# Tail of the masked-sum kernel: the hand-over of the row sums from TensorE to VectorE, and the accumulation of the fold and the last block in `t_ps`

A Trainium2 kernel in Tile, reviewed for correctness before it was run.

## The reference

~~~python
import numpy as np
def setup_inputs():
    B, S, D = 8, 8192, 512
    return {
        "x": np.random.randn(B, S, D).astype(np.float32),
        "lengths": np.random.randint(16, S, size=(B,)).astype(np.int64),
        "w": np.random.randn(D, D).astype(np.float32),
    }
def reference(x, lengths, w):
    B, S, D = x.shape
    pos = np.arange(S)[None, :, None]
    mask = (pos < lengths[:, None, None]).astype(np.float32)
    masked = x * mask
    cs = np.cumsum(masked, axis=1)
    midpoints = (lengths // 2).clip(0)
    b_idx = np.arange(B)
    mid_features = cs[b_idx, midpoints, :]
    return np.matmul(mid_features[:, None, :], w).squeeze(1).astype(np.float32)
import numpy as _np_drawn
_drawn = setup_inputs
def setup_inputs():
    _np_drawn.random.seed(118111574)
    return _drawn()
~~~

## The kernel before

This version passed the check below.

~~~python
from contextlib import ExitStack
import concourse.bass as bass
import concourse.tile as tile
from concourse import mybir
from concourse._compat import with_exitstack
F32 = mybir.dt.float32
I32 = mybir.dt.int32
BF16 = mybir.dt.bfloat16
ALU = mybir.AluOpType
ds = bass.ds
P = 128
@with_exitstack
def kernel_body(
    ctx: ExitStack,
    tc: tile.TileContext,
    x: bass.AP,
    lengths: bass.AP,
    w: bass.AP,
    out: bass.AP,
):
    nc = tc.nc
    ctx.enter_context(nc.allow_non_contiguous_dma(reason="lengths"))
    B, S, D = x.shape
    G = 4
    BLK = P * G
    NB = S // 2 // BLK
    NP = 5
    KC = D // P
    PARTS = [(256, 0, 2, 4), (128, 1, 4, 4), (64, 3, 4, 2)]
    WT = B + G * B
    xf = x.rearrange("b s d -> (b s) d")
    lens_words = lengths.tensor.reshape([B]).bitcast(I32).ap().rearrange("(o t) -> o t", o=1)
    ctx.enter_context(
        tc.tile_critical(sync_engine=mybir.EngineType.Pool, no_gpsimd_drain=True)
    )
    def sb(name, shape, dt=F32):
        return ctx.enter_context(nc.sbuf_tensor(name, shape, dt))
    def ps(name, shape):
        return ctx.enter_context(nc.psum_tensor(name, shape, F32))
    def sem(name):
        return tc.alloc_semaphore(name)
    xt = sb("xt", [P, 2, NP, G, D])
    last = sb("last", [P, G, D])
    rem = sb("rem", [P, 2, G, D])
    wt = sb("wt", [P, KC, D])
    lens1 = sb("lens1", [1, 2 * B], I32)
    n_i = sb("n_i", [1, B], I32)
    n_f = sb("n_f", [1, B])
    cut = sb("cut", [1, 1])
    blk_i = sb("blk_i", [1, B + 1], I32)
    ones = sb("ones", [1, P])
    cnt = sb("cnt", [P, B], I32)
    cap = sb("cap", [P, B, G], I32)
    pid = sb("pid", [P, 1], I32)
    m4 = sb("m4", [P, 1], I32)
    sh = sb("sh", [P, 1], I32)
    bits = sb("bits", [P, G], I32)
    thr_i = sb("thr_i", [P, 2], I32)
    thr = sb("thr", [P, G], I32)
    idle = sb("idle", [P, D], BF16)
    table = sb("table", [P, B * (WT + 1)])
    cur = sb("cur", [P, 2, WT])
    zero = sb("zero", [1, P])
    fold_i = sb("fold_i", [P, B], I32)
    fold = sb("fold", [P, B])
    s_sb = sb("s_sb", [P, D])
    t_sb = sb("t_sb", [P, KC, 32])
    o_sb = [sb(f"o_sb{h}", [B, D // 2]) for h in range(2)]
    s_ps = ps("s_ps", [P, D])
    t_ps = ps("t_ps", [P, D])
    o_ps = ps("o_ps", [P, D])
    n_ps = ps("n_ps", [P, D])
    idle_ps = ps("idle_ps", [P, D])
    s_full = [[sem(f"full{q}_{k}") for k in range(NP)] for q in range(2)]
    s_rem = [sem(f"rem{q}") for q in range(2)]
    s_cur = [sem(f"cur{q}") for q in range(2)]
    s_last = [sem(f"last{h}") for h in range(2)]
    s_zero = [sem(f"zero{q}") for q in range(2)]
    s_w, s_len1, s_go, s_out = sem("w"), sem("len1"), sem("go"), sem("out")
    s_pool, s_dve, s_pe = sem("pool"), sem("dve"), sem("pe")
    s_act, s_sum = sem("act"), sem("sum")
    def take(eng, s, n):
        eng.wait_ge(s, n).then_inc(s, -n)
    class Pairs:
        def __init__(self, eng, ready, count):
            self.eng = eng
            self.raw = [eng.alloc_register(f"n_{eng.engine.name}_{i}") for i in range(4)]
            self.t = eng.alloc_register(f"t_{eng.engine.name}")
            self.at = eng.alloc_register(f"pair_{eng.engine.name}")
            eng.reg_mov(self.at, 0)
            eng.wait_ge(ready, count)
            eng.load(self.raw, lens1[:, :4])
        def rows(self, q):
            n = self.raw[2 * q]
            self.eng.reg_alu(self.t, n, 1, ALU.logical_shift_right)
            self.eng.reg_alu(self.t, self.t, 1, ALU.add)
            self.eng.reg_alu(n, self.t, n, ALU.min)
            return n
        def step(self):
            alu, top = self.eng.reg_alu, 2 * B - 4
            alu(self.at, self.at, 4, ALU.add)
            alu(self.at, self.at, top, ALU.min)
            self.eng.load(self.raw, lens1[:, ds(self.eng.snap(self.at, min_val=0, max_val=top), 4)])
    def whole_blocks(eng, n, most, body, k=0):
        if k < most:
            with eng.If_cmp(n, BLK * (k + 1), "IS_GE"):
                body(k)
                whole_blocks(eng, n, most, body, k + 1)
    DVE_SEL, DVE_N, DVE_BLK, DVE_MASK = 1, 5, 10, 31
    DVE_LAST = DVE_MASK + 6
    nc.sync.dma_start(out=lens1[:], in_=lens_words).then_inc(s_len1, 16)
    nc.scalar.dma_start(out=wt[:], in_=w.rearrange("(p kc) d -> p kc d", kc=KC)).then_inc(s_w, 16)
    nc.sync.dma_start(
        out=xt[:, 0, 0], in_=xf[:BLK].rearrange("(p g) d -> p g d", g=G)
    ).then_inc(s_full[0][0], 16)
    block = nc.Block(no_gpsimd_drain=True)
    block.__enter__()
    def rows(eng, at, base, offset, count):
        eng.reg_alu(at, base, offset, ALU.add)
        return xf[ds(eng.snap(at), count)]
    @block.sync
    def _(sp):
        alu = sp.reg_alu
        base, at = sp.alloc_register("sp_base"), sp.alloc_register("sp_at")
        sp.reg_mov(base, 0)
        items = sp.alloc_register("sp_items")
        sp.reg_mov(items, 1)
        until = [[sp.alloc_register(f"until{q}_{k}") for k in range(NP)] for q in range(2)]
        for u in until[0] + until[1]:
            sp.reg_mov(u, 1)
        has_last, last_at = sp.alloc_register("has_last"), sp.alloc_register("last_at")
        sp.reg_mov(has_last, 0)
        sp.reg_mov(last_at, 0)
        least = sp.alloc_register("sp_least")
        sp.reg_mov(least, BLK)
        ns = Pairs(sp, s_len1, 16)
        sp.sem_inc(s_go, 1)
        with sp.Fori(0, B // 2):
            for q in range(2):
                n = ns.rows(q)
                alu(items, items, 1, ALU.add)
                if q == 0:
                    alu(n, n, least, ALU.max)
                    sp.reg_mov(least, 0)
                else:
                    with sp.If_cmp(ns.at, 2 * B - 4, "IS_GE"):
                        alu(has_last, n, 9, ALU.logical_shift_right)
                        alu(has_last, has_last, 1, ALU.min)
                        alu(last_at, has_last, 9, ALU.logical_shift_left)
                        alu(n, n, last_at, ALU.subtract)
                        alu(last_at, n, ~(BLK - 1), ALU.bitwise_and)
                        alu(last_at, last_at, base, ALU.add)
                def load(k):
                    sp.dma_start(
                        out=xt[:, q, k % NP],
                        in_=rows(sp, at, base, k * BLK, BLK).rearrange("(p g) d -> p g d", g=G),
                    ).then_inc(s_full[q][k % NP], 16)
                def load_block(k):
                    sp.wait_ge(s_sum, until[q][k % NP])
                    alu(items, items, 1, ALU.add)
                    sp.reg_mov(until[q][k % NP], items)
                    if (q, k) == (0, 0):
                        with sp.If_cmp(ns.at, 1, "IS_GE"):
                            load(k)
                    else:
                        load(k)
                whole_blocks(sp, n, NB, load_block)
                alu(base, base, S, ALU.add)
            ns.step()
        with sp.If_cmp(has_last, 1, "IS_GE"):
            from_rows = rows(sp, at, last_at, 0, BLK).rearrange("(p g) d -> p g d", g=G)
            for h in range(2):
                sp.dma_start(
                    out=last[:, 2 * h:2 * h + 2], in_=from_rows[:, 2 * h:2 * h + 2]
                ).then_inc(s_last[h], 16)
        sp.wait_ge(s_dve, DVE_LAST)
        sp.dma_start(out=out[:, :D // 2], in_=o_sb[0][:]).then_inc(s_out, 16)
    @block.scalar
    def _(act):
        alu = act.reg_alu
        base, at = act.alloc_register("act_base"), act.alloc_register("act_at")
        act.reg_mov(base, 0)
        items = act.alloc_register("act_items")
        act.reg_mov(items, 1)
        until = [act.alloc_register(f"until_rem{q}") for q in range(2)]
        for u in until:
            act.reg_mov(u, 1)
        least = act.alloc_register("act_least")
        act.reg_mov(least, 1)
        act.memzero(rem[:, 0]).then_inc(s_zero[0], 1)
        ns = Pairs(act, s_go, 1)
        t = ns.t
        with act.Fori(0, B // 2):
            for q in range(2):
                n = ns.rows(q)
                act.wait_ge(s_zero[q], 1)
                act.wait_ge(s_sum, until[q])
                alu(items, items, 1, ALU.add)
                alu(until[q], items, 1, ALU.max)
                alu(t, n, 9, ALU.logical_shift_right)
                if q == 0:
                    alu(t, t, least, ALU.max)
                    act.reg_mov(least, 0)
                alu(items, items, t, ALU.add)
                for count, start, step, g in PARTS:
                    alu(t, n, count, ALU.bitwise_and)
                    with act.If_cmp(t, 1, "IS_GE"):
                        alu(t, n, ~(2 * count - 1), ALU.bitwise_and)
                        act.dma_start(
                            out=rem[start::step, q, :g],
                            in_=rows(act, at, base, t, count).rearrange("(p g) d -> p g d", g=g),
                        ).then_inc(s_rem[q], 16)
                    with act.Else():
                        act.sem_inc(s_rem[q], 16)
                alu(at, n, ~63, ALU.bitwise_and)
                alu(at, at, base, ALU.add)
                alu(t, n, 63, ALU.bitwise_and)
                def load_last(count):
                    to = rem[3::4, q, 2:] if count > 32 else rem[3:4 * count:4, q, 2:3]
                    act.dma_start(
                        out=to,
                        in_=xf[ds(act.snap(at), count)].rearrange("(g p) d -> p g d", g=to.shape[1]),
                    ).then_inc(s_rem[q], 16)
                with act.If_cmp(t, 33, "IS_GE"):
                    load_last(64)
                with act.Else():
                    with act.If_cmp(t, 17, "IS_GE"):
                        load_last(32)
                    with act.Else():
                        with act.If_cmp(t, 1, "IS_GE"):
                            load_last(16)
                        with act.Else():
                            act.sem_inc(s_rem[q], 16)
                alu(base, base, S, ALU.add)
            ns.step()
        act.wait_ge(s_pe, B + 5)
        for j in range(2):
            copy = act.copy(out=o_sb[1][:, j * P:(j + 1) * P], in_=o_ps[64 + 32 * j:64 + 32 * j + B, :P])
        copy.then_inc(s_act, 1)
        act.wait_ge(s_act, 1)
        act.dma_start(out=out[:, D // 2:], in_=o_sb[1][:]).then_inc(s_out, 16)
    @block.gpsimd
    def _(pool):
        pool.sem_inc(s_sum, 1)
        pool.iota(pid[:], pattern=[[0, 1]], base=0, channel_multiplier=1)
        pool.iota(thr_i[:], pattern=[[P, 2]], base=0, channel_multiplier=1)
        pool.iota(fold_i[:], pattern=[[-1, B]], base=128, channel_multiplier=1).then_inc(s_pool, 1)
        pool.memset(idle[:], 1.0).then_inc(s_pool, 1)
        pool.wait_ge(s_dve, DVE_BLK)
        pool.memset(rem[:, 1], 0.0).then_inc(s_zero[1], 1)
    @block.vector
    def _(dve):
        done = 0
        def step(do, *args, **kw):
            nonlocal done
            if done:
                dve.wait_ge(s_dve, done)
            do(*args, **kw).then_inc(s_dve, 1)
            done += 1
        step(dve.memset, zero[:], 0.0)
        assert done == DVE_SEL
        step(dve.memset, ones[:], 1.0)
        dve.wait_ge(s_len1, 16)
        step(dve.tensor_scalar, out=n_i[:], in0=lens1[:, ::2], scalar1=1, scalar2=None,
             op0=ALU.logical_shift_right)
        step(dve.tensor_scalar, out=n_i[:], in0=n_i[:], scalar1=1, scalar2=None, op0=ALU.add)
        step(dve.tensor_tensor, out=n_f[:], in0=n_i[:], in1=lens1[:, ::2], op=ALU.min)
        assert done == DVE_N, done
        step(dve.tensor_copy, out=blk_i[:, :B], in_=n_f[:])
        step(dve.tensor_scalar, out=blk_i[:, :1], in0=n_f[:, :1], scalar1=BLK, scalar2=None, op0=ALU.max)
        step(dve.tensor_scalar, out=cut[:], in0=n_f[:, B - 1:], scalar1=BLK, scalar2=None, op0=ALU.is_ge)
        step(dve.tensor_copy, out=blk_i[:, B:], in_=cut[:])
        step(dve.scalar_tensor_tensor, out=blk_i[:, B - 1:B], in0=cut[:], scalar=float(-BLK),
             in1=n_f[:, B - 1:], op0=ALU.mult, op1=ALU.add)
        assert done == DVE_BLK, done
        step(dve.memset, table[:], 0.0)
        tab = table[:].rearrange("p (b q) -> p b q", b=B)
        step(dve.memset, tab[:, :, 0:1], 1.0)
        step(dve.memset, t_ps[:, :P], 0.0)
        step(dve.memset, bits[:], 256)
        step(dve.memset, thr[:], 0)
        dve.wait_ge(s_pool, 1)
        step(dve.tensor_scalar, out=m4[:], in0=pid[:], scalar1=3, scalar2=None, op0=ALU.bitwise_and)
        step(dve.tensor_scalar, out=pid[:], in0=pid[:], scalar1=1, scalar2=None, op0=ALU.bitwise_and)
        step(dve.tensor_scalar, out=sh[:], in0=m4[:], scalar1=1, scalar2=None, op0=ALU.is_gt)
        step(dve.tensor_scalar, out=sh[:], in0=sh[:], scalar1=1, scalar2=None, op0=ALU.add)
        step(dve.tensor_tensor, out=sh[:], in0=sh[:], in1=pid[:], op=ALU.mult)
        step(dve.tensor_tensor, out=bits[:], in0=bits[:], in1=sh[:].to_broadcast((P, G)),
             op=ALU.logical_shift_right)
        step(dve.tensor_scalar, out=m4[:], in0=m4[:], scalar1=3, scalar2=None, op0=ALU.is_equal)
        step(dve.tensor_tensor, out=bits[:, 2:], in0=bits[:, 2:], in1=m4[:].to_broadcast((P, 2)),
             op=ALU.subtract)
        step(dve.tensor_scalar, out=thr_i[:], in0=thr_i[:], scalar1=2, scalar2=None,
             op0=ALU.logical_shift_right)
        step(dve.tensor_tensor, out=thr[:, 2:], in0=thr_i[:], in1=m4[:].to_broadcast((P, 2)),
             op=ALU.mult)
        step(dve.tensor_scalar, out=fold_i[:], in0=fold_i[:], scalar1=31, scalar2=None,
             op0=ALU.bitwise_and)
        step(dve.tensor_scalar, out=fold[:], in0=fold_i[:], scalar1=0, scalar2=None,
             op0=ALU.is_equal)
        dve.wait_ge(s_pe, 1)
        step(dve.tensor_copy, out=cnt[:], in_=n_ps[:, :B])
        step(dve.tensor_scalar, out=table[:, :1], in0=cnt[:, :1], scalar1=BLK, scalar2=None,
             op0=ALU.is_ge)
        step(dve.tensor_tensor, out=cap[:], in0=cnt[:].unsqueeze(2).to_broadcast((P, B, G)),
             in1=bits[:].unsqueeze(1).to_broadcast((P, B, G)), op=ALU.bitwise_and)
        step(dve.tensor_tensor, out=tab[:, :, B:B + G * B:B], in0=cap[:],
             in1=thr[:].unsqueeze(1).to_broadcast((P, B, G)), op=ALU.is_gt)
        assert done == DVE_MASK, done
        for b in range(B):
            if b == 0:
                dve.wait_ge(s_dve, done)
            if b >= 2:
                dve.wait_ge(s_pe, b + 1)
            dve.tensor_copy(out=cur[:, b % 2], in_=table[:, b * WT:(b + 1) * WT]).then_inc(s_cur[b % 2], 1)
        n = [dve.alloc_register(f"n_dve_{b}") for b in range(B)]
        dve.load(n, blk_i[:, :B])
        total, due = dve.alloc_register("total"), dve.alloc_register("due")
        dve.reg_mov(total, B + 1)
        for r in n:
            dve.reg_alu(r, r, 9, ALU.logical_shift_right)
            dve.reg_alu(total, total, r, ALU.add)
        dve.reg_alu(due, total, B + 1, ALU.max)
        dve.wait_ge(s_sum, due)
        for h in range(2):
            step(dve.tensor_copy, out=s_sb[:, 2 * P * h:2 * P * (h + 1)], in_=s_ps[:, 2 * P * h:2 * P * (h + 1)])
        dve.wait_ge(s_pe, B + 3)
        for h in range(2):
            step(dve.transpose, out=t_sb[:, 2 * h:2 * h + 2].rearrange("p k c -> p (k c)"),
                 in_=t_ps[:, :P].rearrange("p (c k) -> p k c", k=KC)[:, 2 * h:2 * h + 2])
        assert done == DVE_LAST - 2
        dve.wait_ge(s_pe, B + 5)
        for j in range(2):
            step(dve.tensor_copy, out=o_sb[0][:, j * P:(j + 1) * P], in_=o_ps[32 * j:32 * j + B, :P])
    @block.tensor
    def _(pe):
        def add(j, weights, rows):
            return pe.matmul(s_ps[32 * j:32 * j + B], lhsT=weights, rhs=rows,
                             start=False, stop=False, skip_group_check=True,
                             tile_position=(0, 32 * j))
        def keep_busy():
            for _ in range(2):
                pe.matmul(idle_ps[:], lhsT=idle[:, :P], rhs=idle[:], start=True, stop=True)
        def add_column(j, weights, row, **kw):
            return pe.matmul(t_ps[32 * j:32 * j + B, :P], lhsT=weights, rhs=row[:, P * j:P * (j + 1)],
                             stop=False, skip_group_check=True, tile_position=(0, 32 * j), **kw)
        with pe.Fori(0, 2) as i:
            with pe.If(i >= 1):
                pe.wait_ge(s_dve, DVE_SEL)
                pe.matmul(s_ps[:], lhsT=zero[:], rhs=zero[:, :1].to_broadcast((1, D)), start=True,
                          stop=False, skip_group_check=True)
                pe.wait_ge(s_dve, DVE_N)
                pe.matmul(n_ps[:, :B], lhsT=ones[:], rhs=n_f[:], start=True, stop=True).then_inc(s_pe, 1)
                pe.wait_ge(s_pool, 2)
                pe.wait_ge(s_dve, DVE_BLK)
                ns = [pe.alloc_register(f"n_pe_{b}") for b in range(B + 1)]
                pe.load(ns, blk_i[:])
                pe.wait_ge(s_dve, DVE_MASK)
                with pe.Fori(0, B // 2):
                    for q in range(2):
                        keep_busy()
                        take(pe, s_cur[q], 1)
                        take(pe, s_rem[q], 16 * (len(PARTS) + 1))
                        for j in range(G):
                            mm = add(j, cur[:, q, B + j * B:2 * B + j * B], rem[:, q, j])
                            if j == 0:
                                mm.then_inc(s_pe, 1)
                        mm.then_inc(s_sum, 1)
                        n = ns[q]
                        def add_block(k):
                            if k:
                                keep_busy()
                            take(pe, s_full[q][k], 16)
                            for j in range(G):
                                mm = add(j, cur[:, q, :B], xt[:, q, k, j])
                            mm.then_inc(s_sum, 1)
                        with pe.Fori(0, -(-NB // NP)):
                            whole_blocks(pe, n, NP, add_block)
                            pe.reg_alu(n, n, NP * BLK, ALU.subtract)
                            pe.reg_alu(n, n, 0, ALU.max)
                    for to, of in zip(ns[:B], ns[2:B]):
                        pe.reg_mov(to, of)
                keep_busy()
                for j in range(4):
                    if j % 2 == 0:
                        pe.wait_ge(s_dve, DVE_MASK + 1 + j // 2)
                    mm = add_column(j, fold[:], s_sb, start=True)
                mm.then_inc(s_pe, 1)
                with pe.If_cmp(ns[B], 1, "IS_GE"):
                    keep_busy()
                    for g in range(G):
                        if g % 2 == 0:
                            pe.wait_ge(s_last[g // 2], 16)
                        for j in range(4):
                            mm = add_column(j, cur[:, 1, :B], last[:, g], start=False)
                    mm.then_inc(s_pe, 1)
                with pe.Else():
                    pe.sem_inc(s_pe, 1)
                pe.wait_ge(s_w, 16)
                for kc in range(KC):
                    if kc % 2 == 0:
                        pe.wait_ge(s_dve, DVE_MASK + 3 + kc // 2)
                    for j in range(4):
                        mm = pe.matmul(o_ps[32 * j:32 * j + B, :P], lhsT=t_sb[:, kc, :B],
                                       rhs=wt[:, kc, j * P:(j + 1) * P],
                                       start=(kc == 0), stop=(kc == KC - 1), tile_position=(0, 32 * j))
                    if kc % 2:
                        mm.then_inc(s_pe, 1)
    block.__exit__(None, None, None)
    nc.sync.wait_ge(s_out, 32)
_INS = ['x', 'lengths', 'w']
_OUTS = [((8, 512), 'float32')]
def kernel(**inputs):
    import numpy as _np
    import concourse.bacc as _bacc
    import concourse.tile as _tile
    from concourse import mybir as _mybir
    from concourse.bass_utils import run_bass_kernel_spmd as _run
    nc = _bacc.Bacc("TRN2", target_bir_lowering=False, num_devices=1)
    arrays, args = {}, []
    for name in _INS:
        a = _np.ascontiguousarray(inputs[name])
        if a.dtype.kind in "iu":
            a = a.astype(_np.int64)
        arrays[f"in_{name}_dram"] = a
        args.append(nc.dram_tensor(f"in_{name}_dram", a.shape, _mybir.dt.from_np(a.dtype), kind="ExternalInput").ap())
    for i, (shape, dtype) in enumerate(_OUTS):
        dt = _mybir.dt.from_np(_np.dtype(dtype))
        args.append(nc.dram_tensor(f"out_{i}_dram", shape, dt, kind="ExternalOutput").ap())
    with _tile.TileContext(nc) as tc:
        kernel_body(tc, *args)
    r = _run(nc, [arrays], core_ids=[0])
    got = tuple(r.results[0][f"out_{i}_dram"] for i in range(len(_OUTS)))
    return got[0]
~~~

## The change

The change shortens the path from the last streamed block to the output product. VectorE no longer computes a register total to wait for on `s_sum`; it waits for one more `s_pe` increment, carried by a tiny matmul that TensorE issues after its last add into `s_ps`. TensorE then adds the first half of the separately loaded last block into `t_ps` while VectorE evacuates `s_ps`, and adds the folded sums and the second half afterwards. Every matmul into `t_ps` accumulates onto the zeros that VectorE wrote there earlier, so the order of the contributions is free.

~~~diff
--- before.py
+++ after.py
@@ -312,17 +312,9 @@
                 dve.wait_ge(s_dve, done)
             if b >= 2:
                 dve.wait_ge(s_pe, b + 1)
             dve.tensor_copy(out=cur[:, b % 2], in_=table[:, b * WT:(b + 1) * WT]).then_inc(s_cur[b % 2], 1)
-        n = [dve.alloc_register(f"n_dve_{b}") for b in range(B)]
-        dve.load(n, blk_i[:, :B])
-        total, due = dve.alloc_register("total"), dve.alloc_register("due")
-        dve.reg_mov(total, B + 1)
-        for r in n:
-            dve.reg_alu(r, r, 9, ALU.logical_shift_right)
-            dve.reg_alu(total, total, r, ALU.add)
-        dve.reg_alu(due, total, B + 1, ALU.max)
-        dve.wait_ge(s_sum, due)
+        dve.wait_ge(s_pe, B + 2)
         for h in range(2):
             step(dve.tensor_copy, out=s_sb[:, 2 * P * h:2 * P * (h + 1)], in_=s_ps[:, 2 * P * h:2 * P * (h + 1)])
         dve.wait_ge(s_pe, B + 3)
         for h in range(2):
@@ -340,11 +332,11 @@
                              tile_position=(0, 32 * j))
         def keep_busy():
             for _ in range(2):
                 pe.matmul(idle_ps[:], lhsT=idle[:, :P], rhs=idle[:], start=True, stop=True)
-        def add_column(j, weights, row, **kw):
+        def add_column(j, weights, row):
             return pe.matmul(t_ps[32 * j:32 * j + B, :P], lhsT=weights, rhs=row[:, P * j:P * (j + 1)],
-                             stop=False, skip_group_check=True, tile_position=(0, 32 * j), **kw)
+                             start=False, stop=False, skip_group_check=True, tile_position=(0, 32 * j))
         with pe.Fori(0, 2) as i:
             with pe.If(i >= 1):
                 pe.wait_ge(s_dve, DVE_SEL)
                 pe.matmul(s_ps[:], lhsT=zero[:], rhs=zero[:, :1].to_broadcast((1, D)), start=True,
@@ -379,24 +371,28 @@
                             pe.reg_alu(n, n, NP * BLK, ALU.subtract)
                             pe.reg_alu(n, n, 0, ALU.max)
                     for to, of in zip(ns[:B], ns[2:B]):
                         pe.reg_mov(to, of)
-                keep_busy()
+                pe.matmul(idle_ps[:1, :1], lhsT=idle[:, :1], rhs=idle[:, :1], start=True,
+                          stop=True).then_inc(s_pe, 1)
+                def add_last(h):
+                    pe.wait_ge(s_last[h], 16)
+                    for g in range(2 * h, 2 * h + 2):
+                        for j in range(4):
+                            mm = add_column(j, cur[:, 1, :B], last[:, g])
+                    return mm
+                with pe.If_cmp(ns[B], 1, "IS_GE"):
+                    add_last(0)
                 for j in range(4):
                     if j % 2 == 0:
                         pe.wait_ge(s_dve, DVE_MASK + 1 + j // 2)
-                    mm = add_column(j, fold[:], s_sb, start=True)
-                mm.then_inc(s_pe, 1)
+                    mm = add_column(j, fold[:], s_sb)
                 with pe.If_cmp(ns[B], 1, "IS_GE"):
-                    keep_busy()
-                    for g in range(G):
-                        if g % 2 == 0:
-                            pe.wait_ge(s_last[g // 2], 16)
-                        for j in range(4):
-                            mm = add_column(j, cur[:, 1, :B], last[:, g], start=False)
+                    mm = add_last(1)
                     mm.then_inc(s_pe, 1)
                 with pe.Else():
-                    pe.sem_inc(s_pe, 1)
+                    pe.matmul(idle_ps[:1, :1], lhsT=idle[:, :1], rhs=idle[:, :1], start=True,
+                              stop=True).then_inc(s_pe, 1)
                 pe.wait_ge(s_w, 16)
                 for kc in range(KC):
                     if kc % 2 == 0:
                         pe.wait_ge(s_dve, DVE_MASK + 3 + kc // 2)
~~~

## The check

The check is the build for the chip, then a run in the instruction-level simulator with its race detector on. The run must end, and the outputs must be finite and agree with the reference within bounds. The ways it can end:

A. it passes
B. a data race: two accesses to the same memory (SBUF, PSUM or DRAM) that nothing orders, a PSUM bank conflict among them
C. a semaphore race: a wait that different increments can meet, or an increment or clear that is not ordered with a wait and can change what the wait sees
D. deadlock or hang: instructions wait on each other for ever, whether the build finds the cycle, the simulator stops, or the run times out
E. NaN or inf turns up in an output or on the way
F. wrong values: finite, but they differ from the reference by more than the check allows
G. a read of memory that was never written or still holds another tile's data, or an access out of bounds
H. the build refuses the kernel: no space, an operand or instruction that the hardware rules do not allow, or a check of the builder such as low-precision accumulation
I. the chip stops the program with an error

## The review, before the run

**`s_pe` counts.** The `n_ps` matmul gives 1. Each of the B items gives 1 at `if j == 0: mm.then_inc(s_pe, 1)`, so the loop ends at B+1 = 9. The tiny matmul on `idle_ps[:1, :1]` makes 10 = B+2. Either `add_last(1)` or the matmul in the `Else` makes 11 = B+3, and kc = 1 and 3 make 12 and 13 = B+5. VectorE waits for B+2, B+3 and B+5, and ScalarE for B+5. The fold matmuls lost their own increment, so no number is counted twice. Only TensorE increments `s_pe`, always from a matmul; the old sequencer-side `pe.sem_inc` is gone.

**`s_ps`.** TensorE writes it in `add`, and VectorE reads it into `s_sb` after `dve.wait_ge(s_pe, B + 2)`. The increment sits on a later matmul that does not touch `s_ps`, so it relies on matmuls completing in program order. The Trainium skill's TensorE page ("Matmul & The Clock Gate") says that they do. The passing version relied on the same rule: the j = 3 matmul alone signalled for all four column tiles. Nothing writes `s_ps` afterwards.

**`t_ps`, the least trusted place.** No matmul into this bank now has `start=True`, so the written bits are whatever they were. `step(dve.memset, t_ps[:, :P], 0.0)` fills all 128 partitions of the used columns. TensorE waits for `s_dve` at `DVE_MASK` = 31 before the item loop, well past that memset. If a bit is set, the first add lands on 0; if it is clear, the first matmul overwrites and sets it. Later matmuls accumulate either way. The PSUM page of the Trainium skill lists zero memset with no `first_mm` as a valid trn2 idiom. Partitions 8–31 of each quadrant stay 0, so the transposes read finite data. With `cut` = 0 the fold is first, and the same argument holds. `skip_group_check=True` remains on these matmuls.

**Reading `t_ps`.** The transposes wait for B+3. In the If branch this is the last matmul of `add_last(1)`; in the Else branch it is a tiny matmul behind the four fold matmuls. TensorE writes only `o_ps` afterwards.

**`last` and `cur`.** SP fills `last[:, 2 * h:2 * h + 2]` with `s_last[h]`, and `add_last(h)` waits for 16 and reads g = 2h and 2h+1. `cur[:, 1]` still holds item 7, was claimed by `take`, and is not rewritten. `ns[B]` is untouched by the register shift, since `zip(ns[:B], ns[2:B])` stops before it.

**Deadlock.** `add_last(0)` now blocks TensorE before the fold. SP issues those loads after its own loop, which needs only GpSimd's first `s_sum` increment and `s_sum` increments TensorE has already queued. VectorE's wait is released by the tiny matmul placed before `add_last(0)`. No cycle exists.

**`s_dve`.** The two copies give 32 and 33, the transposes 34 and 35, and the output copies 36 and 37 = `DVE_LAST`. TensorE's waits at `DVE_MASK + 1 + j // 2` and `DVE_MASK + 3 + kc // 2` still match, and so does the assert.

**`s_sum`.** Its final increments now have no waiter. They sit on TensorE matmuls that precede the `s_pe` increments leading to the output, so they are ordered before the end. SP and ScalarE thresholds are unchanged.

**Banks and operands.** Five PSUM tensors of 2 KiB each occupy separate banks, so TensorE in `t_ps` beside VectorE in `s_ps` is no collision. `idle` is ready after `s_pool` reaches 2. The tiny matmul contracts 128 bf16 rows into one fp32 element, a legal shape, and nobody reads it. The removed VectorE registers had no other user.

**Numerics.** Only the order of fp32 additions changes. Each half of the last block is added once, and the fold once.

The residual risk is a simulator objection to accumulation in a bank that no matmul started, or to the unobserved `s_sum` tail.

A 0.89, B 0.025, C 0.02, D 0.015, E 0.01, F 0.015, G 0.01, H 0.01, I 0.005

Forecast: A

## The result

The version passed the check. It also gave the right result on a Trainium2 chip.

## An earlier try

An earlier version of this change failed with a data race:

~~~text
PsumBankConflict: PSUM bank conflict (core 0): DVE READ(s_ps) and the earlier Activation READ(s_ps) both use PSUM bank 0, partitions 0-31, and nothing orders them: the earlier instruction is Activation instruction #16 and engine DVE is only synchronized with Activation instructions through #2. Two engines may not access one 2048-byte PSUM bank within the same 32-partition quadrant at the same time, reads included and whether or not their bytes overlap (here partitions 0-127 on Activation and 0-127 on DVE): the bank is one single-ported RAM per partition and the hardware does not arbitrate. On trn2 the NEFF runs to completion and NRT reports TRAINIUM_NC_ERROR_TYPE_PSUM_COLLISION (NRT_EXEC_COMPLETED_WITH_ERR, code 1004), a colliding read can return corrupted data and a colliding Activation or DVE write is mostly dropped; measured for every pairing of a PE write, an Activation read or write and a DVE read or write in one block, clean across quadrants and across banks. Order the two with a semaphore wait, or put them on different banks. (neuron-cc's scheduler fences such pairs, in a pass concourse does not run; Tile serializes the accesses to each PSUM bank.)
[cut]
~~~

From that version to this one:

~~~diff
--- before.py
+++ after.py
@@ -107,7 +107,7 @@
                 body(k)
                 whole_blocks(eng, n, most, body, k + 1)
     DVE_SEL, DVE_N, DVE_BLK, DVE_MASK = 1, 5, 10, 31
-    DVE_LAST = DVE_MASK + 5
+    DVE_LAST = DVE_MASK + 6
     nc.sync.dma_start(out=lens1[:], in_=lens_words).then_inc(s_len1, 16)
     nc.scalar.dma_start(out=wt[:], in_=w.rearrange("(p kc) d -> p kc d", kc=KC)).then_inc(s_w, 16)
     nc.sync.dma_start(
@@ -233,13 +233,11 @@
                             act.sem_inc(s_rem[q], 16)
                 alu(base, base, S, ALU.add)
             ns.step()
-        act.wait_ge(s_pe, B + 2)
-        act.copy(out=s_sb[:, 2 * P:], in_=s_ps[:, 2 * P:]).then_inc(s_act, 1)
         act.wait_ge(s_pe, B + 5)
         for j in range(2):
             copy = act.copy(out=o_sb[1][:, j * P:(j + 1) * P], in_=o_ps[64 + 32 * j:64 + 32 * j + B, :P])
         copy.then_inc(s_act, 1)
-        act.wait_ge(s_act, 2)
+        act.wait_ge(s_act, 1)
         act.dma_start(out=out[:, D // 2:], in_=o_sb[1][:]).then_inc(s_out, 16)
     @block.gpsimd
     def _(pool):
@@ -316,7 +314,8 @@
                 dve.wait_ge(s_pe, b + 1)
             dve.tensor_copy(out=cur[:, b % 2], in_=table[:, b * WT:(b + 1) * WT]).then_inc(s_cur[b % 2], 1)
         dve.wait_ge(s_pe, B + 2)
-        step(dve.tensor_copy, out=s_sb[:, :2 * P], in_=s_ps[:, :2 * P])
+        for h in range(2):
+            step(dve.tensor_copy, out=s_sb[:, 2 * P * h:2 * P * (h + 1)], in_=s_ps[:, 2 * P * h:2 * P * (h + 1)])
         dve.wait_ge(s_pe, B + 3)
         for h in range(2):
             step(dve.transpose, out=t_sb[:, 2 * h:2 * h + 2].rearrange("p k c -> p (k c)"),
@@ -384,10 +383,8 @@
                 with pe.If_cmp(ns[B], 1, "IS_GE"):
                     add_last(0)
                 for j in range(4):
-                    if j == 0:
-                        pe.wait_ge(s_dve, DVE_MASK + 1)
-                    if j == 2:
-                        pe.wait_ge(s_act, 1)
+                    if j % 2 == 0:
+                        pe.wait_ge(s_dve, DVE_MASK + 1 + j // 2)
                     mm = add_column(j, fold[:], s_sb)
                 with pe.If_cmp(ns[B], 1, "IS_GE"):
                     mm = add_last(1)
@@ -398,7 +395,7 @@
                 pe.wait_ge(s_w, 16)
                 for kc in range(KC):
                     if kc % 2 == 0:
-                        pe.wait_ge(s_dve, DVE_MASK + 2 + kc // 2)
+                        pe.wait_ge(s_dve, DVE_MASK + 3 + kc // 2)
                     for j in range(4):
                         mm = pe.matmul(o_ps[32 * j:32 * j + B, :P], lhsT=t_sb[:, kc, :B],
                                        rhs=wt[:, kc, j * P:(j + 1) * P],
~~~

## Which parts matter

Each of these was run through the same check:

- the change without its part at lines 344 to 346 (from `def add_column(j, weights, row, **kw):`) of the kernel before: was refused by the build ("ValueError: must provide both start+stop, or neither /   line 327, in kernel_body: @block.tensor /   line 384, in _: add_last(0)")

## Why

**Evacuation of `s_ps`.** This is the place that an earlier try got wrong. `s_ps` is [128, 512] in fp32, so it fills one 2 KiB bank on all partitions. In the earlier try ScalarE ran `act.copy(out=s_sb[:, 2 * P:], in_=s_ps[:, 2 * P:])` after `act.wait_ge(s_pe, B + 2)`, and VectorE read the other columns after the same count. Nothing ordered the two engines, and the check stopped with `PsumBankConflict`. Disjoint columns did not help, because the rule covers the bank and quadrant, reads included.

The passing version gives both halves to VectorE. One engine reads the bank, and `step` puts a wait on `s_dve` before each copy. The later counts moved with it: the copies make 32 and 33, the transposes 34 and 35, the output copies 36 and 37. Leaving the product at `DVE_MASK + 2 + kc // 2`, which is 33 at kc = 0, would have let it start before the first transpose (not run).

**The signal for `s_ps`.** The item loop leaves `s_pe` at B+1 = 9. The matmul on `idle_ps[:1, :1]` makes 10, which `dve.wait_ge(s_pe, B + 2)` awaits. It writes another bank, so it signals for the earlier adds only because matmuls complete in program order. The race detector accepted this ordering.

**Accumulation in `t_ps`.** VectorE zeroes the columns with `step(dve.memset, t_ps[:, :P], 0.0)`. TensorE waits for `DVE_MASK` = 31 before its item loop, which is past that memset. Every add then uses `start=False`. A set bit adds onto zero; a clear bit overwrites the zero and becomes set. Either way `add_last(0)`, the fold and `add_last(1)` sum correctly.

Had the fold kept `start=True`, then with `ns[B]` = 1 it would have come after `add_last(0)`, cleared the bits of each quadrant and overwritten the first half of the last block. The outcome would have been finite wrong values (not run).

The run that kept the old `add_column` shows something narrower. `add_last` passes no `start`, while the helper fixed `stop=False`, and the build refused it: "must provide both start+stop, or neither". It proves that the helper and its new caller belong together, not that the numbers depend on the flag.

**The `Else` branch.** The fold matmuls no longer increment `s_pe`. A matmul therefore replaces `pe.sem_inc(s_pe, 1)`. Formerly a count of B+3 also needed the increment on the last fold matmul. With that removed and the bare `pe.sem_inc` kept, 11 could be reached while fold matmuls were still in flight, and the transposes could read `t_ps` early (not run).

**Output readers.** ScalarE and VectorE both read `o_ps` after B+5, but from different quadrants: 64 and 96 against 0 and 32.

**Not settled.** What is printed does not say which branch on `ns[B]` the check's lengths take, so one side of each `If_cmp` rests on reading alone. No run isolates the tiny matmuls or the fold's flag.

## On a chip

On a chip the `t_ps` bank may hold written bits that earlier kernels left, since the Trainium skill's PSUM page says that they persist within a process and are all set after `nrt_init`. The zero memset makes the sum independent of them on trn2, by that page and by the code. The reported chip run was right, but the bit state in which it started is not shown.

## The review in hindsight

The forecast was right. The deciding step was the `t_ps` paragraph, which worked through a set bit and a clear bit separately and placed the memset before `DVE_MASK`. The `s_pe` and `s_dve` counts were also worked out with real numbers, and they hold.

There are two gaps. Under banks, the review compared only TensorE in `t_ps` with VectorE in `s_ps`. It never listed the two engines that read one bank side by side, ScalarE and VectorE in `o_ps` after B+5. That pair is safe by quadrant, but it has the same form as the conflict that stopped the earlier try. The review also said that `pe.sem_inc` "is gone" without saying why a matmul took its place once the fold lost its increment.

## What to carry to other kernels

When the evacuation of a PSUM tensor is split between two engines, compare banks and 32-partition quadrants, not columns: reads of one bank and quadrant by two engines conflict as well when nothing orders them. When matmuls that accumulate in PSUM change order, look at the start flag of each, because on trn2 a starting matmul clears the written bits of the whole bank on its quadrants. When an increment leaves a matmul, check that the later one standing in for it is attached to a matmul or a drain and not to a nop or `sem_inc` with no drain or covering wait before it, which can fire while matmuls are in flight.
